# A change to a kernel

A Trainium2 kernel in raw Bass. Each change is traced through the code before it is run; then its result is given, and at the end why.

## The inputs

From the reference program:

~~~python
D_MODEL = 1024
BATCH = 1
SEQ = 512
DEPTH = 2
MIX_WIDTH = D_MODEL
A_HEADS = 4
A_HEAD_DIM = MIX_WIDTH // 2 // A_HEADS
A_WIDTH = A_HEADS * A_HEAD_DIM
B_HEADS = 4
B_HEAD_DIM = MIX_WIDTH // 2 // B_HEADS
B_WIDTH = B_HEADS * B_HEAD_DIM
IN_AB = A_WIDTH + 2 * B_WIDTH
CONV_WIDTH = 31
POOL_WINDOWS = (2, 4, 8, 16)
C_GROUPS = len(POOL_WINDOWS)
C_GROUP_DIM = D_MODEL // C_GROUPS
D_FF = int(math.ceil((8 * D_MODEL / 3) / 256) * 256)
N_EVEN = (DEPTH + 1) // 2
N_ODD = DEPTH // 2
RMS_EPS = 1e-6
LN_EPS = 1e-5
GRID_W = 64
CTX_LEN = 256
N_MIXERS = 2
BLOCK = 128
WINDOW = 128
HEAD_DIM = 64
A_HEADS_2 = D_MODEL // HEAD_DIM
A_KV_HEADS = max(1, A_HEADS_2 // 8)
B_HEADS_2 = D_MODEL // (2 * HEAD_DIM)
D_FF_2 = 4 * D_MODEL
N_MOD = 6
ROPE_BASE = 10000.0
SUBLN_EPS = 1e-5
NEG_INF = -1e30
DEEPNORM_ALPHA = (2 * DEPTH) ** 0.25
DEEPNORM_BETA = (8 * DEPTH) ** -0.25
N_A_LAYERS = (DEPTH + 1) // 2
N_B_LAYERS = DEPTH // 2
_drawn_inputs = setup_inputs
def setup_inputs(seed=0):
    out = dict(first_inputs(seed))
    for name, value in second_inputs(seed + 1).items():
        if name != "x":
            out[name + "_2"] = value
    return out
def setup_inputs(seed=0):
    import zlib
    import numpy as np
    out = dict(_drawn_inputs(seed))
    spreads = {}
    factors = {'conv_b': 3.7,
     'conv_ln_b': 7.282,
     'ctx_2': 3.409,
     'b_ada_2': 3.13,
     'a_wq_2': 5.403,
     'a_wk_2': 5.316,
     'a_sink_2': 8.0,
     'b_lq1_2': 64.0,
     'b_lk1_2': 64.0,
     'b_lq2_2': 8.0,
     'b_lk2_2': 64.0,
     'b_subln_g_2': 8.0}
    for name, (base, spread) in spreads.items():
        noise = np.random.default_rng([zlib.crc32(name.encode()), seed]).standard_normal(out[name].shape)
        drawn = base * np.exp(spread * noise) if base else spread * noise
        out[name] = __import__('jax').numpy.asarray(drawn.astype(out[name].dtype))
    for name, factor in factors.items():
        out[name] = (out[name] * factor).astype(out[name].dtype)
    return out
~~~

## The kernel

This version passes the check below. Parts that the changes do not touch are left out, as marked.

~~~python
import math
from contextlib import ExitStack
import numpy as np
import concourse.bass as bass
import concourse.mybir as mybir
F32 = mybir.dt.float32
F32R = mybir.dt.float32r
BF16 = mybir.dt.bfloat16
ALU = mybir.AluOpType
ACT = mybir.ActivationFunctionType
AX_X = mybir.AxisListType.X
P = 128
D = 1024
KT = D // P
T = 512
C = 256
TT = T + C
BLK = 2048
HALF = BLK // 2
RING = 3
QT = T // P
NTT = TT // P
DH = 64
# ... lines 24 to 33 left out
N_MOD = 6
ADA_PAIRS = N_MOD * D // 512
RMS_EPS = 1e-6
LN_EPS = 1e-5
N_SMALL = 3
ALPHA = 4.0 ** 0.25
LAM_INIT = 0.8 - 0.6 * math.exp(-0.3)
SCALE = DH ** -0.5
NEG = -1e30
# ... lines 43 to 50 stand in the diff
B_WOUT = B_WIN + 6
FF_BLOCKS = 5 * FF_IT + 2
B_FF = [B_WOUT + 4, B_WOUT + 4 + FF_BLOCKS + 1]
B_POOL = B_FF[0] + FF_BLOCKS
B_KV = B_FF[1] + FF_BLOCKS
B_WQA = B_KV + 2
B_WOA = B_WQA + 4
ML_BLOCKS = 2 * ML_IT
B_ML0 = B_WOA + 4
# ... lines 60 to 62 left out
N_BLOCKS = B_ML1 + ML_BLOCKS
B_ML = [B_ML0, B_ML1]
_cols = {}
# ... lines 66 to 72 left out
    _cols[_name] = (_n, _n + _w)
    _n += _w
N_VEC = _n
def build(nc, ins, out):
    ctx = ExitStack()
    with ctx:
        def sb(name, shape, dt=F32):
            return ctx.enter_context(nc.sbuf_tensor(name, shape, dt))
# ... lines 81 to 114 left out
        def sem(name):
            name = shared.get(name, (name, 0))[0]
            if name not in sems:
                sems[name] = ctx.enter_context(nc.semaphore(name))
            return sems[name]
        def when(name, count):
            return sem(name), count + shared.get(name, (name, 0))[1]
        def block_used(b):
            return when("w_used", 2 * b + 2)
        X = sb("X", [P, KT, TT])
# ... lines 125 to 128 left out
        wlo = nc.alloc_sbuf_tensor_at("wlo", [P, RING, BLK], F32R, offset=nc.sbuf_base - 4 * RING * BLK)
        tmp = sb("tmp", [P, 4, TT])
        std = sb("std", [P, TT])
        std_r = nc.alloc_sbuf_tensor_at("std_r", [P, TT], F32R, offset=nc.sbuf_base - 4 * TT)
        rstd = sb("rstd", [P, TT])
        rstd_r = nc.alloc_sbuf_tensor_at("rstd_r", [P, TT], F32R, offset=nc.sbuf_base - 4 * TT)
        vec = sb("vec", [P, N_VEC])
        ident = sb("ident", [P, P])
        ones = sb("ones", [P, P])
        epsr = sb("epsr", [P, 3])
        modT = sb("modT", [P, 2, N_MOD * KT, 2])
        s1 = sb("s1", [P, 4, KT, 2])
        s2 = sb("s2", [P, 4, KT, 2])
        rg = sb("rg", [P, 4, KT])
        rb = sb("rb", [P, 4, KT])
# ... lines 144 to 150 stand in the diff
        arena_at = nc.sbuf_base - 4 * ARENA
        def carve(at, *shape):
            n = int(np.prod(shape))
            assert at + n <= ARENA, (at, shape)
            a = arena[:, at:at + n]
            if len(shape) == 2:
                a = a.rearrange("p (a b) -> p a b", a=shape[0])
            if len(shape) == 3:
                a = a.rearrange("p (a b c) -> p a b c", a=shape[0], b=shape[1])
            return a, at + n
        hhi = nc.alloc_sbuf_tensor_at("hhi", [P, 3, 2, TT], F32R, offset=arena_at)
        hlo = nc.alloc_sbuf_tensor_at("hlo", [P, 3, 2, TT], F32R, offset=arena_at + 4 * 6 * TT)
        H_END = 12 * TT
        c4 = nc.alloc_sbuf_tensor_at("c4", [P, KT, P], F32R, offset=arena_at + 4 * (ARENA - KT * P))
        modin, MODIN_END = carve(H_END, 2, TT)
        dft, at = carve(0, 2, QT, T)
        upad, at = carve(at, 4, UP)
        conv, at = carve(at, 4, T)
        pf, at = carve(at, 4, T)
        zz, at = carve(at, 2, QT * 256)
        csd, at = carve(at, 256)
        fmap, at = carve(at, 4 * P)
        csm, at = carve(at, 4, 256)
        assert at <= ARENA - KT * P
        hp, at = carve(0, KT, HPAD)
        pa, at = carve(at, 2, HPAD)
        pb, at = carve(at, 2, HPAD)
        assert at <= H_END
        icnt, at = carve(MODIN_END, 4, T)
        arow, at = carve(at, 2, 256)
        arow = arow[0:4]
        assert at <= ARENA - KT * P
        O, O_END = carve(0, KT, TT)
        cosq, at = carve(MODIN_END, T)
        sinq, at = carve(at, T)
        masks, base = carve(at, 2, P)
# ... lines 187 to 193 stand in the diff
        kd, at = carve(base, 2, TT)
        vA, at = carve(at, NTT, P)
        q01 = nc.alloc_sbuf_tensor_at("q01", [P, 2, TT], F32R, offset=arena_at + 4 * H_END)
        q23 = nc.alloc_sbuf_tensor_at("q23", [P, 2, TT], F32R, offset=arena_at + 4 * at)
        assert at + 2 * TT <= ARENA
        qs = [q01[:, 0, :], q01[:, 1, :], q23[:, 0, :], q23[:, 1, :]]
        rot = tmp[:, 0:2, :]
        swapB = tmp[:, 2:4, 0:T]
        probB = [tmp[:, 0, :], tmp[:, 2, :], std[:, :]]
        probB2 = [tmp[:, 1, :], tmp[:, 3, :]]
        aT, at = carve(O_END, NTT, T)
        assert at <= H_END
        vB, at = carve(H_END, NTT, 256)
        assert at == MODIN_END
        q0 = nc.alloc_sbuf_tensor_at("q0", [P, KT, TT], F32R, offset=arena_at)
        at = base - 2 * P
# ... lines 210 to 215 left out
        psf = ps[:, :, :].rearrange("p b n -> p (b n)")
        def window(n):
            return (max(0, n - 1), min(QT, n + 2)) if n < QT else (0, 0)
        def keys(n):
            return [*range(*window(n)), *range(QT, NTT)]
# ... lines 221 to 227 left out
        def _(sp):
            def load_small(name, dst):
                sp.dma_start(dst, ins[name]).then_inc(sem("small"), 16)
            def load(b, slot, half):
                sp.dma_start(raw[:, slot, half * HALF:(half + 1) * HALF],
                             ins["stream"][b, :, half * HALF:(half + 1) * HALF]).then_inc(sem(f"raw{slot}{half}"), 16)
            for h in range(2):
                sp.dma_start(X[:, 4 * h:4 * h + 4, 0:T], ins["xT"][:, 4 * h:4 * h + 4, :]).then_inc(sem(f"x{h}"), 16)
            sp.dma_start(vec[:, :], ins["vec"]).then_inc(sem("vec"), 16)
# ... lines 237 to 243 left out
            sp.dma_start(ident[:, :], ins["ident"]).then_inc(sem("tables"), 16)
            sp.dma_start(X[:, :, T:TT], ins["ctxT"]).then_inc(sem("tables"), 16)
            with sp.Fori(1, N_BLOCKS // RING) as i:
                for s in range(RING):
                    for half in range(2):
                        sp.wait_ge(*when("w_used", 2 * RING * i + (2 * (s - RING) + half + 1)))
                        load(RING * i + s, s, half)
            for b in range(N_BLOCKS // RING * RING, N_BLOCKS):
                for half in range(2):
                    sp.wait_ge(*when("w_used", 2 * (b - RING) + half + 1))
                    load(b, b % RING, half)
            for h in range(2):
                sp.wait_ge(*when("l4_res", 4 * h + 4))
                sp.dma_start(out[:, 4 * h:4 * h + 4, :], X[:, 4 * h:4 * h + 4, 0:T]).then_inc(sem("stored"), 16)
            sp.wait_ge(*when("stored", 32))
        @block.gpsimd
        def _(pool):
            def split(s, half, loaded, nth):
                part = slice(half * HALF, (half + 1) * HALF)
                pool.wait_ge(*when(f"raw{s}{half}", loaded))
                pool.sem_inc(sem("w_turn"), 1)
# ... lines 265 to 274 stand in the diff
        @block.tensor
        def _(pe):
            def product(dst, cols, b, off, rhs, k, kn):
                mm = None
                for w, part in ((whi, 0), (whi, 1), (wlo, 0)):
                    for c, (c0, n) in enumerate(cols):
                        mm = pe.matmul(dst[c], w[:, b % RING, off:off + P], rhs(k, part, c0, n),
                                       start=(k == 0 and w is whi and part == 0), stop=(k == kn - 1 and w is wlo))
                return mm
            def a_rhs(k, part, c0, n):
                return (Ahi, Alo)[part][:, k, c0:c0 + n]
            def h_rhs(slot):
                return lambda k, part, c0, n: (hhi, hlo)[part][:, slot, k, c0:c0 + n]
# ... lines 288 to 372 left out
            for h in range(4):
# ... lines 374 to 376 left out
                pe.matmul(ps[:, h, :], ones[:, :], tmp[:, h, 0:T], start=True, stop=True).then_inc(sem("cvar"), 1)
# ... lines 378 to 402 left out
            def swiglu(f, name, ready):
                B0 = B_FF[f]
                def up(i, b, at):
                    for part in range(2):
                        ada(b + 2 * part, (at + 2 * part) % RING, part)
                        pe.wait_ge(*when(f"{name}_silu" if part == 0 else f"{name}_mul", 2 * i))
# ... lines 409 to 440 left out
            for g in range(4):
# ... lines 442 to 444 left out
                for m in range(2):
# ... lines 446 to 448 left out
                    for k in range(2):
                        mm = product([ps[:, 4 + j % 4, :]], X_ONLY, B_POOL, g // 2 * HALF + k * 512 + g % 2 * 256 + m * P,
                                     lambda k, part, c0, n: a_rhs(2 * g + k, part, c0, n), k, 2)
# ... lines 452 to 455 left out
            columns("kvA_done", [(B_KV, B_KV)], X_CTX, [[ps[:, 4, :], ps[:, 5, 0:C]], [ps[:, 6, :], ps[:, 7, 0:C]]], "n5_out")
            pe.wait_ge(*when("w_split", 2 * B_KV + 4))
            for k in range(KT):
                mm = product([ps[:, 0, :], ps[:, 1, 0:C]], X_CTX, B_KV + 1, k * 256, a_rhs, k, KT)
            mm.then_inc(sem("w_used"), 2)
            pe.wait_ge(*when("kvA_evac", 3))
            for t in range(NTT):
                mm = pe.transpose(psf[:, 4 * 512 + t * P:4 * 512 + (t + 1) * P], vT[:, t * P:(t + 1) * P], ident[:, :])
# ... lines 464 to 470 stand in the diff
                if last > first:
                    a = mid - (last - first) * P
                    ends = [k for k in (first, last - 1) if k != n]
                    for part in (kh, kl):
                        pe.matmul(psf[:, a:mid], q, part[:, first * P:last * P], start=(part is kh), stop=False,
                                  skip_group_check=True)
                    for k in ends:
                        at = a + (k - first) * P
# ... lines 479 to 495 stand in the diff
                ks = keys(n)
                for t, k in enumerate(ks):
# ... lines 498 to 519 stand in the diff
            def mlp(l, name, cols, ready):
                B0 = B_ML[l]
                slots = 4 // len(cols)
                dsts = [[ps[:, j * len(cols) + c, 0:n] for c, (_, n) in enumerate(cols)] for j in range(2)]
                def up(i, b, at, ready=None):
                    columns(f"{name}_up", [(b, at)], cols, dsts, ready)
                def down(i, b, at, slot):
                    pe.wait_ge(*when(f"{name}_h", 2 * i + 2))
                    for m in range(KT):
                        down_job(name, i, b, at, m, h_rhs(slot), cols, slots)
                up(0, B0, B0, ready)
                with pe.Fori(0, (ML_IT - 1) // 3) as p:
# ... lines 532 to 541 left out
            def diff_turn(u, unit):
                pe.wait_ge(*when("pB", unit + 1))
                pe.wait_ge(*when("aT", unit + 1))
# ... lines 545 to 548 left out
            def diff_values(hh, unit, nth):
                pe.wait_ge(*when("aT", unit + 2))
# ... lines 551 to 556 left out
            pe.sem_inc(sem("turnB"), 3)
            pe.sem_inc(sem("oB_done"), 1)
# ... lines 559 to 598 left out
            for h in range(8):
# ... lines 600 to 602 left out
                pe.matmul(ps[:, 4 + h % 4, :], ones[:, :], tmp[:, h % 4, 0:T], start=True, stop=True).then_inc(sem("oB_ms"), 1)
# ... lines 604 to 608 left out
        def _(act):
            def copy(dst, src, scale=1.0):
                return act.activation(dst, src, ACT.Copy, scale=scale)
            def norm_squares(name, src, ready, before, each, width):
                for k in range(KT):
# ... lines 614 to 619 left out
                    act.activation(tmp[:, k % 4, 0:width], src[:, k, 0:width], ACT.Square).then_inc(sem(f"{name}_sq"), 1)
            def norm_std(name, bank, cols, eps):
                act.wait_ge(*when(f"{name}_sum", KT))
                for c, (c0, n) in enumerate(cols):
                    act.activation(std[:, c0:c0 + n], ps[:, bank + c, 0:n], ACT.Sqrt, scale=1.0 / D,
                                   bias=epsr[:, eps:eps + 1]).then_inc(sem(f"{name}_std"), 1)
            def split_hi(name, src, ready, each, width):
                for k in range(KT):
                    act.wait_ge(*when(ready, each * (k + 1)))
                    copy(Ahi[:, k, 0:width], src(k)).then_inc(sem(f"{name}_hi"), 1)
# ... lines 630 to 642 left out
            def layernorm(name, cols, bank, use):
# ... lines 644 to 648 left out
                for k in range(KT):
                    act.wait_ge(*when(f"{name}_y", k + 1))
                    bias = v("ln2_b", KT + k) if use is None else rb[:, use, k:k + 1]
                    act.activation(X[:, k, 0:width], X[:, k, 0:width], ACT.Identity, bias=bias).then_inc(sem(f"{name}_res"), 1)
# ... lines 653 to 655 left out
            act.activation(lamt[:, 2:4], lamt[:, 0:2], ACT.Exp).then_inc(sem("lam"), 1)
            for t, j in enumerate((2, 3, 6, 7)):
# ... lines 658 to 661 left out
                act.activation(tmp[:, t, 0:T], ps[:, j, :], ACT.Sigmoid).then_inc(sem("sig"), 1)
            act.wait_ge(*when("csm_done", 1))
            for c in range(2):
                copy(csm[:, :, c * P:(c + 1) * P], ps[:, 4 + c, :].rearrange("p (h e) -> p h e", h=HEADS_A)).then_inc(sem("csm"), 1)
            for h in range(HEADS_A):
# ... lines 667 to 671 left out
                copy(pf[:, h, :], ps[:, h, :]).then_inc(sem("pf"), 1)
            def fourier_mid(h):
# ... lines 674 to 677 left out
                copy(zz[:, h % 2, :], psf[:, zb:zb + 1024]).then_inc(sem("z"), 1)
            def fourier_out(h):
                act.wait_ge(*when("y_done", h + 1))
                copy(Ahi[:, h, 0:T], ps[:, h, :]).then_inc(sem("mix_hi"), 1)
# ... lines 682 to 691 left out
            copy(c4[:, :, 0:2], csil[:, :, :]).then_inc(sem("c4"), 1)
            for h in range(4):
                act.wait_ge(*when("cd", h + 1))
                act.activation(tmp[:, h, 0:T], conv[:, h, :], ACT.Square).then_inc(sem("csq"), 1)
            for h in range(4):
                act.wait_ge(*when("cvar", h + 1))
                act.activation(pf[:, h, :], ps[:, h, :], ACT.Sqrt, scale=1.0 / P, bias=epsr[:, 1:2]).then_inc(sem("cstd"), 1)
            for h in range(4):
                act.wait_ge(*when("cy", h + 1))
                act.activation(tmp[:, h, 0:T], conv[:, h, :], ACT.Silu, bias=v("conv_ln_b", h)).then_inc(sem("csilu"), 1)
            for h in range(4):
                act.wait_ge(*when("csilu", h + 1))
                copy(Ahi[:, 4 + h, 0:T], tmp[:, h, 0:T]).then_inc(sem("mix_hi"), 1)
            def swiglu(f, name):
                B0 = B_FF[f]
                def rows(b_a, gap):
                    for e in range(2):
                        act.wait_ge(*block_used(b_a + gap * e))
                        copy(arow[:, e, :], ps[0:4, 6 + e, 0:256]).then_inc(sem(f"{name}_arow"), 1)
                def step(i, b, slot, first):
                    rows(b, 1 if first else 2)
                    for j in range(2):
                        if j:
                            act.wait_ge(*block_used(b + 2 if first else b + 1))
# ... lines 716 to 719 left out
                        act.activation(tmp[:, 2 + j, 0:T], ps[:, j, :], ACT.Silu).then_inc(sem(f"{name}_silu"), 1)
                    for j in range(2):
                        act.wait_ge(*when(f"{name}_mul", 2 * i + j + 1))
                        copy(hhi[:, slot, j, 0:T], tmp[:, j, 0:T]).then_inc(sem(f"{name}_hi"), 1)
# ... lines 724 to 734 left out
            for k in range(KT):
                act.wait_ge(*when("pool_y", k // 2 + 1))
                copy(Ahi[:, k, 0:T], tmp[:, k % 4, 0:T]).then_inc(sem("pool_hi"), 1)
# ... lines 738 to 748 left out
            copy(maskb[:, 0, :], ident[:, :]).then_inc(sem("maskb"), 1)
            copy(maskb[:, 1:3, :], masks).then_inc(sem("maskb"), 1)
            for j in range(2):
# ... lines 752 to 756 left out
                copy(kd[:, j, T:TT], ps[:, bank + 1, 0:C])
                swap_halves(swapA, j, ps[:, bank, :], 1.0).then_inc(sem("kvA_swap"), 1)
            act.wait_ge(*block_used(B_KV + 1))
            copy(vT[:, 0:T], ps[:, 0, :])
            copy(vT[:, T:TT], ps[:, 1, 0:C]).then_inc(sem("kvA_evac"), 1)
            for j in range(8):
                if j % 2:
                    act.wait_ge(*block_used(B_WQA + j // 2))
                else:
                    act.wait_ge(*when("qA_done", j // 2 + 1))
                bank = 2 * (j % 4)
                copy(O[:, j, T:TT], ps[:, bank + 1, 0:C], SCALE)
                if j < 2:
                    act.wait_ge(*when("kvA_evac", 3))
# ... lines 771 to 777 stand in the diff
                    half = slice(DH * (h % 2), DH * (h % 2) + DH)
                    copy(qs[h][half], O[half, bass.ds(4 * g + (2 * e + h // 2), 1), :].rearrange("p a t -> p (a t)")).then_inc(sem("qs_hi"), 1)
                act.wait_ge(*when("qA_evac", 8))
# ... lines 781 to 808 stand in the diff
                copy(Ahi[:, k, :], O[:, k, :]).then_inc(sem("OA_hi"), 1)
            layernorm("l1", X_CTX, 2, 1)
            def mlp(l, name, cols):
                B0 = B_ML[l]
                width = sum(n for _, n in cols)
                def step(i, b_u, slot, first):
                    for j in range(2):
                        if j:
# ... lines 817 to 819 left out
                        if not first:
                            act.wait_ge(*when(f"{name}_mul", 2 * i + j - 1))
                        for c, (c0, n) in enumerate(cols):
                            mm = act.activation(tmp[:, 2 + j, c0:c0 + n], ps[:, j * len(cols) + c, 0:n], ACT.Relu)
                        mm.then_inc(sem(f"{name}_relu"), 1)
                    for j in range(2):
                        act.wait_ge(*when(f"{name}_mul", 2 * i + j + 1))
                        copy(hhi[:, slot, j, 0:width], tmp[:, j, 0:width]).then_inc(sem(f"{name}_hi"), 1)
# ... lines 828 to 833 left out
            act.sem_inc(sem("aT"), 1)
            act.sem_inc(sem("vB"), 2)
            act.sem_inc(sem("sB_free"), 2)
            with act.Fori(0, 4) as st:
# ... lines 838 to 854 left out
                def key_swap(m):
# ... lines 856 to 861 left out
                    copy(rot[:, m, T:TT], ps[:, 7, 0:C]).then_inc(sem("qkB_free1"), 1)
# ... lines 863 to 872 left out
                for t in range(NTT):
# ... lines 874 to 877 left out
                    copy(vB[:, t, :], ps[:, 4 + t % 2, 0:256]).then_inc(sem("vB"), 1)
                for u in range(10):
                    if 1 <= u < 9:
                        act.wait_ge(*when("denB", 16 * st + 2 * u - 1))
                        p0 = probB[(u - 1) % 3]
                        copy(p0, p0, sm[:, (u - 1) % 4, 4:5]).then_inc(sem("p0B"), 1)
                    if u < 8:
                        act.wait_ge(*when("turnB", 8 * st + u + (2 if u < 2 else 1)))
                        for t in range(2):
# ... lines 887 to 889 left out
                            act.activation((probB2[u % 2] if t else probB[u % 3]), psf[:, a:a + TT], ACT.Exp, bias=c[:, t:t + 1],
                                           accum_out=c[:, 2 + t:3 + t]).then_inc(sem("sB_free"), 1)
                    if u >= 2:
# ... lines 893 to 895 left out
                        copy(aT[:, :, n * P:(n + 1) * P],
                             psf[:, 4 * 512:4 * 512 + TT].rearrange("p (t q) -> p t q", t=NTT)).then_inc(sem("aT"), 1)
            for i in range(12):
                if i < 8:
                    act.wait_ge(*when("oB_t", 2 * i + 2))
                    act.activation(tmp[:, i % 4, 0:T], tmp[:, i % 4, 0:T], ACT.Square).then_inc(sem("oB_sq"), 1)
                if 0 <= i - 2 < 8:
# ... lines 903 to 906 left out
                    act.activation(aT[:, h % 2, :], ps[:, 4 + h % 4, :], ACT.Sqrt, scale=1.0 / P,
                                   bias=epsr[:, 2:3]).then_inc(sem("oB_std"), 1)
                if i >= 4:
                    h = i - 4
                    act.wait_ge(*when("oB_r", 3 * h + 3))
                    copy(Ahi[:, h, 0:T], O[:, h, 0:T]).then_inc(sem("OB_hi"), 1)
# ... lines 913 to 916 left out
        def _(dve):
            def split_lo(out_sem, hi_sem, k, src, width):
                dve.wait_ge(*when(hi_sem, k + 1))
                dve.tensor_tensor(Alo[:, k, 0:width], src, Ahi[:, k, 0:width], ALU.subtract).then_inc(sem(out_sem), 1)
            def norm_rstd(name, n_std, width):
                dve.wait_ge(*when(f"{name}_std", n_std))
                dve.reciprocal(rstd[:, 0:width], std[:, 0:width]).then_inc(sem(f"{name}_rstd"), 1)
# ... lines 924 to 927 left out
            def rms(name, g):
                norm_rstd(name, 1, T)
                for k in range(KT + 1):
                    if k < KT:
                        scaled(name, k, g, tmp[:, k % 4, 0:T]).then_inc(sem(f"{name}_y"), 1)
                    if k >= 1:
                        split_lo(f"{name}_out", f"{name}_hi", k - 1, tmp[:, (k - 1) % 4, 0:T], T)
            def modulated(name, k, use, c, c0, n):
                if k >= 2 and c == 0:
                    dve.wait_ge(*when(f"{name}_out", k - 1))
                dve.scalar_tensor_tensor(out=modin[:, k % 2, c0:c0 + n], in0=X[:, k, c0:c0 + n], scalar=s1[:, use, k, c:c + 1],
                                         in1=rstd[:, c0:c0 + n], op0=ALU.mult, op1=ALU.mult).then_inc(sem(f"{name}_m"), 1)
# ... lines 940 to 946 left out
            def layernorm(name, cols, bank, use):
                width = sum(n for _, n in cols)
                dve.wait_ge(*when(f"{name}_mu", 1))
                for k in range(KT):
                    for c, (c0, n) in enumerate(cols):
                        dve.scalar_tensor_tensor(out=X[:, k, c0:c0 + n], in0=ps[:, bank + c, 0:n], scalar=-1.0 / D,
                                                 in1=X[:, k, c0:c0 + n], op0=ALU.mult, op1=ALU.add).then_inc(sem(f"{name}_d"), 1)
# ... lines 954 to 1031 left out
            def swiglu(f, name):
                B0 = B_FF[f]
                dve.sem_inc(sem(f"{name}_dfree"), 8)
                def mods(pair):
                    dve.wait_ge(*when(f"{name}_sel", pair + 1))
                    a = _cols["b_ada"][0] + f * 2 * N_MOD * KT
                    dve.tensor_tensor(modT[:, f, bass.ds(4 * pair, 4), :].rearrange("p k s -> p (k s)"), ps[:, 6, 0:8],
                                      vec[:, bass.ds(8 * pair + a, 8)], ALU.add).then_inc(sem(f"{name}_ada"), 1)
                def hidden(i, b_u, j, first=False):
# ... lines 1041 to 1047 left out
                    dve.tensor_tensor(tmp[:, j, 0:T], ps[:, 2 + j, :], tmp[:, 2 + j, 0:T], ALU.mult).then_inc(sem(f"{name}_mul"), 1)
                def hidden_lo(i, slot, j):
                    dve.wait_ge(*when(f"{name}_hi", 2 * i + j + 1))
                    dve.tensor_tensor(hlo[:, slot, j, 0:T], tmp[:, j, 0:T], hhi[:, slot, j, 0:T],
                                      ALU.subtract).then_inc(sem(f"{name}_h"), 1)
                def add_down(i, b_d, m):
# ... lines 1054 to 1058 left out
                    dve.tensor_tensor(X[:, m, 0:T], ps[:, 4 + m % 2, :], X[:, m, 0:T], ALU.add).then_inc(sem(f"{name}_dfree"), 1)
# ... lines 1060 to 1089 left out
            for g in range(5):
                if g < 4:
# ... lines 1092 to 1095 left out
                    for d in range(g + 1):
# ... lines 1097 to 1100 left out
                        dve.tensor_tensor(dst[:, :, 0:width], src[:, :, 0:width], src[:, :, 1 << d:(1 << d) + width],
                                          ALU.add).then_inc(sem("win"), 1)
# ... lines 1103 to 1105 left out
                    other = (pb, pa)[g % 2]
                    dve.wait_ge(*when("win", n_win))
                    for m in range(2):
                        dve.tensor_tensor(other[:, m, 0:T], src[:, m, start:start + T], icnt[:, g, :], ALU.mult).then_inc(sem("win"), 1)
# ... lines 1110 to 1113 left out
                    dve.tensor_tensor(tmp[:, 2 * (g % 2):2 * (g % 2) + 2, 0:T], other[:, :, 0:T],
                                      hp[:, 2 * g:2 * g + 2, PADP:PADP + T], ALU.subtract).then_inc(sem("pool_y"), 1)
# ... lines 1116 to 1120 left out
            for j in range(8):
# ... lines 1122 to 1125 left out
                dve.scalar_tensor_tensor(out=X[:, j, 0:T], in0=ps[:, 4 + j % 4, :], scalar=v("pool_scale", j), in1=X[:, j, 0:T],
                                         op0=ALU.mult, op1=ALU.add).then_inc(sem("pool_evac"), 1)
# ... lines 1128 to 1133 left out
            for use, (layer, shift, gain, bias) in enumerate(uses):
                sc = modT[:, layer, (shift + 1) * KT:(shift + 2) * KT, :]
                dve.tensor_scalar(s1[:, use, :, :], sc, 1.0, None, ALU.add).then_inc(sem("mods"), 1)
                dve.tensor_scalar(rg[:, use, :], v(*gain, KT), ALPHA, None, ALU.mult).then_inc(sem("mods"), 1)
                if bias:
                    dve.tensor_scalar(rb[:, use, :], v(*bias, KT), ALPHA, None, ALU.mult).then_inc(sem("mods"), 1)
# ... lines 1140 to 1142 left out
            for use, (layer, shift, gain, bias) in enumerate(uses[1:], 1):
                for src in range(2):
                    dve.tensor_tensor(s2[:, use, :, src], s1[:, use, :, src], v(*bias, KT), ALU.mult).then_inc(sem("mods"), 1)
            dve.wait_ge(*when("mods", 18))
            for use, (layer, shift, gain, bias) in enumerate(uses):
                if bias:
                    dve.tensor_tensor(s2[:, use, :, :], s2[:, use, :, :], modT[:, layer, shift * KT:(shift + 1) * KT, :],
                                      ALU.add).then_inc(sem("mods"), 1)
                for src in range(2 if bias else 1):
                    dve.tensor_tensor(s1[:, use, :, src], s1[:, use, :, src], v(*gain, KT), ALU.mult).then_inc(sem("mods"), 1)
# ... lines 1153 to 1155 left out
            for k in range(KT + 1):
                if k < KT:
                    modulated("n5", k, 0, 0, 0, T)
                    dve.tensor_scalar(modin[:, k % 2, T:TT], X[:, k, T:TT], s1[:, 0, k, 1:2], None, ALU.mult).then_inc(sem("n5_m"), 1)
# ... lines 1160 to 1162 left out
            for k in range(KT):
                dve.tensor_scalar(X[:, k, T:TT], X[:, k, T:TT], ALPHA, None, ALU.mult)
                dve.scalar_tensor_tensor(out=X[:, k, 0:T], in0=X[:, k, 0:T], scalar=rg[:, 0, k:k + 1], in1=rstd[:, 0:T],
                                         op0=ALU.mult, op1=ALU.mult).then_inc(sem("n5_res"), 1)
            def rotate(dst, src, scale, half, plain_sem, rot_sem, out_sem):
                dve.scalar_tensor_tensor(out=dst, in0=src, scalar=scale, in1=cosq, op0=ALU.mult,
                                         op1=ALU.mult).then_inc(sem(plain_sem[0]), 1)
                dve.tensor_tensor(half, half, sinq, ALU.mult).then_inc(sem(rot_sem[0]), 1)
                dve.wait_ge(*when(plain_sem[0], plain_sem[1]))
                dve.wait_ge(*when(rot_sem[0], rot_sem[1]))
                dve.tensor_tensor(dst, dst, half, ALU.add).then_inc(sem(out_sem), 1)
            def move(dst, src):
                return dve.tensor_scalar(dst, src, 1.0, None, ALU.mult)
            for j in range(2):
                dve.wait_ge(*when("kvA_swap", j + 1))
                rotate(kd[:, j, 0:T], ps[:, 4 + 2 * j, :], 1.0, swapA[:, j, :], ("kvA_cos", j + 1), ("kvA_sin", j + 1), "kvA_evac")
            dve.wait_ge(*when("vA_done", 1))
            dve.tensor_copy(vA.rearrange("p t d -> p (t d)"), psf[:, 4 * 512:4 * 512 + TT]).then_inc(sem("vA"), 1)
            for j in range(8):
                dve.wait_ge(*when("qA_swap", j + 1))
                rotate(O[:, j, 0:T], ps[:, 2 * (j % 4), :], SCALE, swapA[:, j % 2, :], ("qA_cos", j + 1), ("qA_sin", j + 1), "qA_evac")
            dve.wait_ge(*when("vA", 1))
            dve.wait_ge(*when("kvA_evac", 3))
            dve.wait_ge(*when("qA_evac", 8))
            dve.sem_inc(sem("oA"), 1)
            with dve.Fori(0, 2) as g:
                def take_query(e, h):
                    half = slice(DH * (h % 2), DH * (h % 2) + DH)
# ... lines 1191 to 1197 stand in the diff
                for h in range(4):
# ... lines 1199 to 1215 stand in the diff
                    four = ps[0:DH, 6, :].rearrange("p (t h q) -> p h t q", t=2, h=2)
# ... lines 1217 to 1240 stand in the diff
            for j in range(8):
                if j % 2:
                    dve.wait_ge(*block_used(B_WOA + j // 2))
                else:
                    dve.wait_ge(*when("woA_done", j // 2 + 1))
                for c, (c0, n) in enumerate(X_CTX):
                    mm = dve.scalar_tensor_tensor(out=X[:, j, c0:c0 + n], in0=ps[:, 2 * (j % 4) + c, 0:n],
                                                  scalar=mod(0, 2, j, c), in1=X[:, j, c0:c0 + n], op0=ALU.mult, op1=ALU.add)
                mm.then_inc(sem("woA_evac"), 1)
            layernorm("l1", X_CTX, 0, 1)
            def mlp(l, name, cols):
                B0 = B_ML[l]
                width = sum(n for _, n in cols)
                dve.sem_inc(sem(f"{name}_dfree"), 8)
                def hidden(i, j, first=False):
# ... lines 1256 to 1259 left out
                    dve.tensor_tensor(tmp[:, j, 0:width], r, r, ALU.mult).then_inc(sem(f"{name}_mul"), 1)
                def hidden_lo(i, slot, j):
                    dve.wait_ge(*when(f"{name}_hi", 2 * i + j + 1))
                    dve.tensor_tensor(hlo[:, slot, j, 0:width], tmp[:, j, 0:width], hhi[:, slot, j, 0:width],
                                      ALU.subtract).then_inc(sem(f"{name}_h"), 1)
# ... lines 1265 to 1293 left out
            dve.sem_inc(sem("qkB_free0"), 1)
            dve.sem_inc(sem("qkB_free1"), 1)
            dve.sem_inc(sem("qkB"), 2)
            dve.sem_inc(sem("oB"), 1)
            with dve.Fori(0, 4) as st:
                def turned(r, bank, scale, free):
                    dve.wait_ge(*when("swB", 4 * st + r + 1))
                    if r >= 2:
                        dve.wait_ge(*when("qkB_lo", 4 * st + r - 1))
                    rotate(rot[:, r % 2, 0:T], ps[:, bank, :], scale, swapB[:, r % 2, :], (f"qkB_free{bank - 6}", 3 * st + free),
                           ("sinB", 4 * st + r + 1), "qkB")
# ... lines 1305 to 1313 left out
                def key_lo(m):
                    dve.wait_ge(*when("qkB_hi", 4 * st + 3 + m))
                    for t in range(2):
                        rows, other = slice(DH * t, DH * t + DH), slice(DH - DH * t, 2 * DH - DH * t)
# ... lines 1318 to 1327 left out
                def divisors(u):
                    unit = 8 * st + u
                    c = sm[:, u % 4, :]
                    dve.wait_ge(*when("sB_free", 2 * unit + 4))
                    dve.reciprocal(c[:, 4:6], c[:, 2:4]).then_inc(sem("denB"), 1)
                    dve.wait_ge(*when("denB", 2 * unit + 1))
                    dve.tensor_tensor(c[:, 6:7], c[:, 5:6], lamt[:, 5:6], ALU.mult).then_inc(sem("denB"), 1)
                def finish(u):
                    unit = 8 * st + u
                    p0, p1 = probB[u % 3], probB2[u % 2]
                    dve.wait_ge(*when("denB", 2 * unit + 2))
                    dve.wait_ge(*when("p0B", unit + 1))
                    dve.scalar_tensor_tensor(out=p0, in0=p1, scalar=sm[:, u % 4, 6:7], in1=p0, op0=ALU.mult,
                                             op1=ALU.add).then_inc(sem("pB"), 1)
                def take_values(hh):
                    head = 2 * st + hh
                    dve.wait_ge(*when("oB_done", head + 2))
                    move(O[:, bass.ds(head, 1), 0:T].rearrange("p a t -> p (a t)"), ps[:, 6, :]).then_inc(sem("oB"), 1)
                for u in range(9):
                    if u >= 1:
                        divisors(u - 1)
                    if u < 8:
                        for t in range(2):
                            a = 2 * t * 512 + P
                            dve.wait_ge(*when("sB", 16 * st + 2 * u + t + 1))
                            dve.tensor_reduce(sm[:, u % 4, t:t + 1], psf[:, a:a + TT], AX_X, ALU.max,
                                              negate=True).then_inc(sem("nmB"), 1)
# ... lines 1355 to 1359 left out
            for i in range(12):
                if i < 8:
# ... lines 1362 to 1365 left out
                    dve.tensor_scalar(tmp[:, i % 4, 0:T], O[:, i, 0:T], SUB_SCALE, SUB_CLAMP, ALU.mult, ALU.min).then_inc(sem("oB_t"), 1)
                    dve.wait_ge(*when("oB_t", 2 * i + 1))
                    dve.tensor_scalar(tmp[:, i % 4, 0:T], tmp[:, i % 4, 0:T], -SUB_CLAMP, None, ALU.max).then_inc(sem("oB_t"), 1)
# ... lines 1369 to 1372 left out
                if 0 <= i - 3 < 8:
                    h = i - 3
                    dve.wait_ge(*when("oB_std", h + 1))
                    dve.reciprocal(aT[:, 4 + h % 2, :], aT[:, h % 2, :]).then_inc(sem("oB_r"), 1)
                    dve.wait_ge(*when("oB_r", 3 * h + 1))
                    dve.wait_ge(*when("oB_flag", h + 1))
                    dve.tensor_tensor(aT[:, 4 + h % 2, :], aT[:, 4 + h % 2, :], aT[:, 2 + h % 2, :], ALU.mult).then_inc(sem("oB_r"), 1)
                    dve.wait_ge(*when("oB_r", 3 * h + 2))
                    dve.scalar_tensor_tensor(out=O[:, h, 0:T], in0=O[:, h, 0:T], scalar=lamt[:, 6:7], in1=aT[:, 4 + h % 2, :],
                                             op0=ALU.mult, op1=ALU.mult).then_inc(sem("oB_r"), 1)
# ... lines 1383 to 1385 left out
            for j in range(8):
# ... lines 1387 to 1390 left out
                dve.scalar_tensor_tensor(out=X[:, j, 0:T], in0=ps[:, j, :], scalar=mod(1, 2, j, 0), in1=X[:, j, 0:T],
                                         op0=ALU.mult, op1=ALU.add).then_inc(sem("woB_evac"), 1)
# ... lines 1393 to 1403 left out
    both = np.stack([np.cos(ang), -np.sin(ang)])
# ... lines 1405 to 1485 left out
~~~

## The check

Each version is built for the chip and then run in the instruction-level simulator with its race detector on. The run must end, and the outputs must be finite and agree with the reference within bounds. A version can fail by a data race, a semaphore race, a deadlock, NaN or inf, wrong values, a read of memory that it has not written, or a refusal by the build. The simulator fills memory that was never written with NaN and refuses most reads of bytes that still belong to an earlier tile.

## Change 1, to the kernel above

~~~diff
--- before.py
+++ after.py
@@ -43,8 +43,12 @@
 SUB_SCALE = 2.0 ** -40
 SUB_CLAMP = 2.0 ** 30
 SUB_OVER = 2.0 ** 48
-UNITS = [(e, n, h) for e in range(2) for n in range(NTT) for h in range(4)]
+Q_TILES = [*range(QT, NTT), *range(QT)]
+UNITS = [(e, n, h) for e in range(2) for n in Q_TILES for h in range(4)]
 N_UNITS = len(UNITS)
+LEAD = 3
+ACT_LAG = 1
+DVE_LAG = 1
 X_ONLY = [(0, T)]
 X_CTX = [(0, T), (T, C)]
 B_WIN = 0
@@ -144,7 +148,7 @@
         csil = sb("csil", [P, KT, 2])
         sel4 = sb("sel4", [4, 2])
         lamt = sb("lamt", [P, 8])
-        sm = sb("sm", [P, 4, 8])
+        sm = sb("sm", [P, 8, 8])
         maskb = sb("maskb", [P, 3, P], BF16)
         ARENA = 16128
         arena = sb("arena", [P, ARENA])
@@ -187,7 +191,7 @@
         swapA = modin[:, :, 0:T]
         vT = tmp[:, 1, :]
         kh, kl = std_r, rstd_r
-        probA = [tmp[:, i, 0:640] for i in (2, 3, 0)]
+        probA = [tmp[:, i, 0:641] for i in (2, 3, 0, 1)]
         ptA, at = carve(O_END, 5, T)
         vcur, at = carve(at, NTT, DH)
         assert at <= H_END
@@ -265,10 +269,20 @@
                 pool.tensor_scalar(whi[:, s, part], raw[:, s, part], 1.0, 1.0, ALU.mult, ALU.mult).then_inc(sem("w_hi"), 1)
                 pool.wait_ge(*when("w_hi", nth))
                 pool.tensor_tensor(wlo[:, s, part], raw[:, s, part], whi[:, s, part], ALU.subtract).then_inc(sem("w_split"), 1)
-            with pool.Fori(0, N_BLOCKS // RING) as i:
-                for s in range(RING):
-                    for half in range(2):
-                        split(s, half, 16 * i + 16, 2 * RING * i + (2 * s + half + 1))
+            def split_rings(first, end):
+                with pool.Fori(first, end) as i:
+                    for s in range(RING):
+                        for half in range(2):
+                            split(s, half, 16 * i + 16, 2 * RING * i + (2 * s + half + 1))
+            split_rings(0, -(-B_WOA // RING))
+            with pool.Fori(0, 2) as g:
+                for u in range(N_UNITS):
+                    e, n, h = UNITS[u]
+                    pool.wait_ge(*when("denA", N_UNITS * g + u + 1))
+                    pool.sem_inc(sem("pool_turn"), 1)
+                    prob = probA[u % 4][:, 0:len(keys(n)) * P]
+                    pool.tensor_scalar(prob, prob, sm[:, u % 8, 2:3], 1.0, ALU.mult, ALU.mult).then_inc(sem("pA"), 1)
+            split_rings(-(-B_WOA // RING), N_BLOCKS // RING)
             for b in range(N_BLOCKS // RING * RING, N_BLOCKS):
                 for half in range(2):
                     split(b % RING, half, 16 * (b // RING) + 16, 2 * b + half + 1)
@@ -464,7 +478,7 @@
             mm.then_inc(sem("vA_done"), 1)
             pe.wait_ge(*when("vA", 1))
             dense("qA", B_WQA, X_CTX, None)
-            def window_scores(u, h, n):
+            def window_scores(u, g, e, h, n):
                 q = qs[h][:, n * P:(n + 1) * P]
                 mid = 2 * (u % 2) * 512 + 512
                 first, last = window(n)
@@ -479,17 +493,22 @@
                         pe.matmul(psf[:, at:at + P], maskb[:, 0, :], maskb[:, 1 if k < n else 2, :], start=False,
                                   stop=(k == ends[-1]), skip_group_check=True)
                 for part in (kh, kl):
-                    mm = pe.matmul(psf[:, mid:mid + C], q, part[:, T:TT], start=(part is kh), stop=(part is kl))
-                return mm
+                    pe.matmul(psf[:, mid:mid + C], q, part[:, T:TT], start=(part is kh), stop=(part is kl))
+                sink = vec[:, bass.ds(8 * g + (_cols["sink"][0] + 4 * e + h), 1)]
+                return pe.matmul(psf[:, mid + C:mid + C + 1], ident[:, :], sink, start=True, stop=True)
+            def turned(u, t):
+                at = (4 + u % 2) * 512 + t * P if t < 4 else 7 * 512
+                return psf[:, at:at + P]
             def window_turn(u, n, unit):
                 pe.wait_ge(*when("pA", unit + 1))
                 pe.wait_ge(*when("ptA", unit + 1))
                 for t in range(len(keys(n))):
-                    mm = pe.transpose(psf[:, 4 * 512 + t * P:4 * 512 + (t + 1) * P], probA[u % 3][:, t * P:(t + 1) * P],
-                                      ident[:, :])
+                    if t == 4:
+                        pe.wait_ge(*when("ptA", unit + 2))
+                    mm = pe.transpose(turned(u, t), probA[u % 4][:, t * P:(t + 1) * P], ident[:, :])
                 mm.then_inc(sem("turnA"), 1)
             def window_values(n, unit, nth, g, nth_of_head):
-                pe.wait_ge(*when("ptA", unit + 2))
+                pe.wait_ge(*when("ptA", unit + 3))
                 pe.wait_ge(*when("oA", nth + 1))
                 if nth_of_head == 0:
                     pe.wait_ge(*when("vcur", g + 1))
@@ -498,22 +517,23 @@
                     mm = pe.matmul(ps[0:DH, 6, :], vcur[:, k, :], ptA[:, t, :], start=(t == 0), stop=(t == len(ks) - 1))
                 mm.then_inc(sem("oA_done"), 1)
             pe.wait_ge(*when("maskb", 2))
-            pe.sem_inc(sem("turnA"), 3)
+            pe.sem_inc(sem("turnA"), 4)
             pe.sem_inc(sem("oA_done"), 1)
             with pe.Fori(0, 2) as g:
                 pe.wait_ge(*when("ks", g + 1))
-                for u in range(N_UNITS + 3):
+                for u in range(N_UNITS + LEAD + 1):
                     unit = N_UNITS * g + u
                     if u < N_UNITS:
                         e, n, h = UNITS[u]
-                        if n == 0:
+                        if n == Q_TILES[0]:
                             pe.wait_ge(*when("qs", 8 * g + 4 * e + h + 1))
                         pe.wait_ge(*when("sA_free", unit + 1))
-                        window_scores(u, h, n).then_inc(sem("sA"), 1)
-                    if 2 <= u < N_UNITS + 2:
-                        window_turn(u - 2, UNITS[u - 2][1], unit - 2)
-                    if u >= 3 and UNITS[u - 3][2] == 3:
-                        window_values(UNITS[u - 3][1], unit - 3, N_UNITS // 4 * g + (u - 3) // 4, g, (u - 3) // 4)
+                        window_scores(u, g, e, h, n).then_inc(sem("sA"), 1)
+                    if LEAD <= u < N_UNITS + LEAD:
+                        window_turn(u - LEAD, UNITS[u - LEAD][1], unit - LEAD)
+                    v_u = u - LEAD - 1
+                    if v_u >= 0 and UNITS[v_u][2] == 3:
+                        window_values(UNITS[v_u][1], unit - LEAD - 1, N_UNITS // 4 * g + v_u // 4, g, v_u // 4)
             dense("woA", B_WOA, X_CTX, "OA_split")
             pe.wait_ge(*when("woA_evac", 5))
             layernorm("l1", X_CTX, "woA_evac", 0)
@@ -771,7 +791,7 @@
                 else:
                     act.wait_ge(*when("qA_evac", j - 1))
                 swap_halves(swapA, j % 2, ps[:, bank, :], SCALE).then_inc(sem("qA_swap"), 1)
-            act.sem_inc(sem("ptA"), 1)
+            act.sem_inc(sem("ptA"), 2)
             act.sem_inc(sem("sA_free"), 2)
             with act.Fori(0, 2) as g:
                 def take_query(e, h):
@@ -781,28 +801,32 @@
                 copy(kh[:, :], kd[:, bass.ds(g, 1), :].rearrange("p a t -> p (a t)")).then_inc(sem("ks_hi"), 1)
                 for h in range(4):
                     take_query(0, h)
-                for u in range(N_UNITS + 2):
+                def take_turned(u):
+                    e, n, h = UNITS[u]
+                    nk = len(keys(n))
+                    four = (4 + u % 2) * 512
+                    act.wait_ge(*when("turnA", N_UNITS * g + u + 5))
+                    act.wait_ge(*when("oA_done", N_UNITS // 4 * g + u // 4 + 1))
+                    if nk > 4:
+                        copy(ptA[:, 4, h * P:(h + 1) * P], psf[:, 7 * 512:7 * 512 + P])
+                        nk = 4
+                    copy(ptA[:, 0:nk, h * P:(h + 1) * P],
+                         psf[:, four:four + nk * P].rearrange("p (t q) -> p t q", t=nk)).then_inc(sem("ptA"), 1)
+                for u in range(N_UNITS + LEAD + ACT_LAG):
+                    if u >= LEAD + ACT_LAG:
+                        take_turned(u - LEAD - ACT_LAG)
                     if u < N_UNITS:
                         e, n, h = UNITS[u]
                         unit = N_UNITS * g + u
                         W = len(keys(n)) * P
                         a = 2 * (u % 2) * 512 + 512 + C - W
-                        c = sm[:, u % 4, :]
-                        sink = vec[:, bass.ds(8 * g + (_cols["sink"][0] + 4 * e + h), 1)]
+                        c = sm[:, u % 8, :]
                         act.wait_ge(*when("nmA", unit + 1))
                         act.wait_ge(*when("turnA", unit + 1))
-                        act.activation(probA[u % 3][:, 0:W], psf[:, a:a + W], ACT.Exp, bias=c[:, 1:2],
-                                       accum_out=c[:, 2:3]).then_inc(sem("sA_free"), 1)
-                        act.activation(c[:, 3:4], sink, ACT.Exp, bias=c[:, 1:2]).then_inc(sem("esA"), 1)
-                        if e == 0 and n == NTT - 1:
+                        act.activation(probA[u % 4][:, 0:W + 1], psf[:, a:a + W + 1], ACT.Exp, bias=c[:, 0:1],
+                                       accum_out=c[:, 1:2]).then_inc(sem("sA_free"), 1)
+                        if e == 0 and n == Q_TILES[-1]:
                             take_query(1, h)
-                    if u >= 2:
-                        e, n, h = UNITS[u - 2]
-                        nk = len(keys(n))
-                        act.wait_ge(*when("turnA", N_UNITS * g + u - 2 + 4))
-                        act.wait_ge(*when("oA_done", N_UNITS // 4 * g + (u - 2) // 4 + 1))
-                        copy(ptA[:, 0:nk, h * P:(h + 1) * P],
-                             psf[:, 4 * 512:4 * 512 + nk * P].rearrange("p (t q) -> p t q", t=nk)).then_inc(sem("ptA"), 1)
             for k in range(KT):
                 if k == 0:
                     act.wait_ge(*when("oA", 25))
@@ -1191,7 +1215,7 @@
                     other = slice(DH - DH * (h % 2), 2 * DH - DH * (h % 2))
                     dve.wait_ge(*when("qs_hi", 8 * g + (4 * e + h + 1)))
                     dve.tensor_tensor(qs[h][other], O[half, bass.ds(4 * g + (2 * e + h // 2), 1), :].rearrange("p a t -> p (a t)"),
-                                      qs[h][half], ALU.subtract).then_inc(sem("qs"), 1)
+                                       qs[h][half], ALU.subtract).then_inc(sem("qs"), 1)
                 dve.wait_ge(*when("ks_hi", g + 1))
                 dve.tensor_tensor(kl[:, :], kd[:, bass.ds(g, 1), :].rearrange("p a t -> p (a t)"), kh[:, :],
                                   ALU.subtract).then_inc(sem("ks"), 1)
@@ -1199,17 +1223,6 @@
                     take_query(0, h)
                 dve.wait_ge(*when("oA_done", N_UNITS // 4 * g + 1))
                 move(vcur, vA[:, :, bass.ds(DH * g, DH)]).then_inc(sem("vcur"), 1)
-                def finish(u):
-                    unit = N_UNITS * g + u
-                    c = sm[:, u % 4, :]
-                    dve.wait_ge(*when("esA", unit + 1))
-                    dve.wait_ge(*when("sA_free", unit + 3))
-                    dve.tensor_tensor(c[:, 4:5], c[:, 2:3], c[:, 3:4], ALU.add).then_inc(sem("denA"), 1)
-                    dve.wait_ge(*when("denA", 2 * unit + 1))
-                    dve.reciprocal(c[:, 5:6], c[:, 4:5]).then_inc(sem("denA"), 1)
-                    dve.wait_ge(*when("denA", 2 * unit + 2))
-                    prob = probA[u % 3][:, 0:len(keys(UNITS[u][1])) * P]
-                    dve.tensor_scalar(prob, prob, c[:, 5:6], None, ALU.mult).then_inc(sem("pA"), 1)
                 def take_values(u):
                     e, n, _ = UNITS[u]
                     dve.wait_ge(*when("oA_done", N_UNITS // 4 * g + u // 4 + 2))
@@ -1217,24 +1230,24 @@
                     for h in range(2):
                         mm = move(O[DH * h:DH * h + DH, bass.ds(4 * g + 2 * e, 2), n * P:(n + 1) * P], four[:, h])
                     mm.then_inc(sem("oA"), 1)
-                for u in range(N_UNITS + 4):
+                for u in range(N_UNITS + LEAD + 2):
                     if u < N_UNITS:
                         e, n, h = UNITS[u]
                         unit = N_UNITS * g + u
                         W = len(keys(n)) * P
                         a = 2 * (u % 2) * 512 + 512 + C - W
-                        c = sm[:, u % 4, :]
-                        sink = vec[:, bass.ds(8 * g + (_cols["sink"][0] + 4 * e + h), 1)]
                         dve.wait_ge(*when("sA", unit + 1))
-                        dve.tensor_reduce(c[:, 0:1], psf[:, a:a + W], AX_X, ALU.max).then_inc(sem("mxA"), 1)
-                        dve.wait_ge(*when("mxA", unit + 1))
-                        dve.tensor_scalar(c[:, 1:2], c[:, 0:1], sink, -1.0, ALU.max, ALU.mult).then_inc(sem("nmA"), 1)
-                    if 1 <= u < N_UNITS + 1:
-                        finish(u - 1)
-                    if u < N_UNITS and e == 0 and n == NTT - 1:
-                        take_query(1, h)
-                    if u >= 4 and UNITS[u - 4][2] == 3:
-                        take_values(u - 4)
+                        dve.tensor_reduce(sm[:, u % 8, 0:1], psf[:, a:a + W + 1], AX_X, ALU.max,
+                                          negate=True).then_inc(sem("nmA"), 1)
+                        if e == 0 and n == Q_TILES[-1]:
+                            take_query(1, h)
+                    if DVE_LAG <= u < N_UNITS + DVE_LAG:
+                        c = sm[:, (u - DVE_LAG) % 8, :]
+                        dve.wait_ge(*when("sA_free", N_UNITS * g + u - DVE_LAG + 3))
+                        dve.reciprocal(c[:, 2:3], c[:, 1:2]).then_inc(sem("denA"), 1)
+                    v_u = u - LEAD - 2
+                    if v_u >= 0 and UNITS[v_u][2] == 3:
+                        take_values(v_u)
             for k in range(KT):
                 split_lo("OA_split", "OA_hi", k, O[:, k, :], TT)
             dve.wait_ge(*when("n5_res", KT))
~~~

### Trace

1. Hunks in order.
- Constants: `Q_TILES = [4,5,0,1,2,3]`, `LEAD=3`, both lags 1.
- `sm` grows to [P,8,8].
- `probA` becomes four 641-wide slots: tmp 2, 3, 0, 1.
- Pool: weight splitting is cut at ceil(B_WOA/3). Between the parts, 96 in-place multiplies of `probA` wait on `denA` and raise `pA`; `pool_turn` is new.
- PE: a sink column at mid+256 (bank 1 or 3). Transposes go to bank 4+u%2, the fifth to bank 7. `turnA` starts at 4, and the waits and lags change.
- ACT: `ptA` starts at 2, `take_turned` runs at lag 4, one Exp covers W+1 columns, `esA` is gone.
- DVE: negated max, a reciprocal at lag 1, `finish` and `mxA` gone, `take_values` at lag 5.

2. Shapes. Keys number 2 for n=4,5; 4 for n=0,3; 5 for n=1,2. W is 256, 512 or 640, so W+1 ≤ 641 fits a 768-wide tmp row. With a = mid+256-W, the range a..mid+256 is contiguous in `psf`. At n=1, u even: a=128, mid=512, sink column 768, in bank 1. Every column read is written: window from a to mid, context 512..767, sink 768.

3. Sink matmul. Does `start=True` in bank 1 harm the context sums? It clears bits, not data, and the context group ended with `stop=(part is kl)`. Nothing accumulates there again before the next `part is kh` start. `ident` times a [P,1] fp32 column gives that column, with the old index 8g+4e+h. It is the returned matmul, so `sA` fires after all the others; matmuls complete in program order. The PE read of `vec` has no direct wait on its load. PE waits on `qs` from DVE, whose earlier instructions use `vec` columns; DVE's own wait for that load is in left-out lines.

4. Softmax. The reduce gives -max including the sink, as bias `c[:,0:1]`. The Exp sums W+1 terms into c1, equal to the old sum plus exp(sink-max). The reciprocal goes to c2 and Pool scales only W columns. The values agree with the old formula.

5. Score ring. `sA_free` starts at 2. PE waits for unit+1, meaning Exp(unit-2), which itself followed reduce(unit-2) through `nmA`. Unit 0 needs 1, unit 47 needs 48. Scores of opposite parity use other banks.

6. Prob ring. `turnA` is 4+k+1 after turn k. Exp(unit) waits unit+1, so turn(unit-4) is done: the matching four-slot distance. Slot 3 is tmp 1, the old `vT`. Could unit 3, whose wait the initial 4 meets, overwrite `vT` early? ACT also waits `nmA`; DVE reached that only after `vA_done`, which follows the transposes that read `vT`. Closed.

7. Pool handoff. `denA` rises once per unit; DVE waited `sA_free` ≥ unit+3, exactly Exp(unit). Pool therefore sees both prob and c2. PE waits `pA` ≥ unit+1, raised by Pool's write. No other incrementer of `denA` or `pA` is printed. The operands are SBUF fp32 with a [P,1] scalar, without PSUM, legal for GpSimd. Each core stays in its own partitions. `pool_turn` has no waiter.

8. `sm` reuse at distance 8. Recip(u) writes c2 after Exp(u), which implies turn(u-4), hence Pool(u-4), hence Pool's read at u-8. Exp(u) writes c1 after turn(u-4), whose `pA` followed recip(u-4), so recip(u-8) too. DVE's c0 write follows its own `sA_free` wait for the unit eight back. 48 is divisible by 2, 4 and 8, so slots carry over g.

9. Turned banks. `ptA` is 2+k+1 after take k. Turn(unit) waits unit+1: take(unit-2), same bank parity. At t==4, unit+2 means take(unit-1), protecting bank 7. ACT reads bank 7 first without an increment and puts it on the next copy; ScalarE is strict FIFO, so the later copy's completion covers both. Values wait unit+3, take(unit) itself, with all four heads. Bank 6 is separate and held by `oA`. Bank 7's last earlier reader, the qA context copy on ACT, precedes `ks_hi`, `ks` and the scores.

10. `ptA` buffer. take(4q) waits `oA_done` ≥ 12g+q+1, values of quartet q-1. PE issues those at u=4q+3; ACT takes 4q at index 4q+4. Turn(4q), issued before those values, needs at most take(4q-1), which needs only quartet q-2. No cycle.

11. Progress elsewhere. At u=4 ACT needs turn(0), at PE u=3, needing Pool(0), needing recip(0) at DVE u=1. In the middle, DVE u=20 waits for `qs_hi` before recip(19). ACT needs take(16), Exp(20); turn(16) at PE u=19 needs recip(16), DVE u=17. Quartet-3 values at PE u=19 need take_values of quartet 2, DVE u=16. All are behind. Last trips: PE turn 47 at u=50, values at 51; ACT take 47 at 51; DVE take_values at 52. `oA` ends at 25, as `OA_hi` expects.

12. Query reload. `take_query(1,h)` at n=3 follows Exp of the last e=0 unit of that head, so its scores are read. DVE follows `qs_hi`. PE's first e=1 tile is n=4 and waits `qs`. Results overwrite only O heads already copied.

13. Pool and the weight stream. Could the first splitting part block on blocks past B_WOA? The highest block is at most B_WOA+1; its load needs block ≤ B_WOA-2, a WQA block used before attention. The rest resumes after unit 95, which needs no further weights. The nth formulas continue across the cut.

14. Space. `sm` adds 128 bytes per partition. The complete sum needs left-out allocations. The left-out `shared` table, which can offset counts, would matter if it built on the final value of `denA`, `turnA` or `ptA`; nothing printed shows that.

15. Weighing. No fault follows from the printed lines. The riskiest new access is Pool's in-place scaling of `probA`, closed by `denA` before it and `pe.wait_ge(*when("pA", unit + 1))` after it. Bank 7 is next, closed by the `ptA` unit+2 wait. The version is expected to pass, with residual risk in the unseen semaphore table.

Verdict before the run: it passes the check (chance of passing: 83 in 100).

### Result

The version passed the check.

## Why change 1 passed

A near version failed with a data race:

~~~text
RaceCondition: Serialization hazard (Pool instruction with Q7 core 4 writing SBUF partitions 64-79 then Pool instruction with Q7 core 0 writing SBUF partitions 64-79): the earlier instruction is Pool instruction #576 and engine Pool is only synchronized with Pool instructions through #575 when the current instruction issues; two Q7 cores both reading, or both writing, the same 16 SBUF partitions at the same time can corrupt data and hang the Pool engine (seen on trn2 hardware). Make the Pool engine wait for the earlier instruction's completion before it issues the current one.
Earlier instruction:
[cut]
~~~

From that version to this one:

~~~diff
--- before.py
+++ after.py
@@ -277,13 +277,4 @@
             split_rings(0, -(-B_WOA // RING))
             with pool.Fori(0, 2) as g:
-                def take_query(e, h):
-                    half = slice(DH * (h % 2), DH * (h % 2) + DH)
-                    other = slice(DH - DH * (h % 2), 2 * DH - DH * (h % 2))
-                    pool.wait_ge(*when("qs_hi", 8 * g + (4 * e + h + 1)))
-                    pool.sem_inc(sem("pool_turn"), 1)
-                    pool.tensor_tensor(qs[h][other], O[half, bass.ds(4 * g + (2 * e + h // 2), 1), :].rearrange("p a t -> p (a t)"),
-                                       qs[h][half], ALU.subtract).then_inc(sem("qs"), 1)
-                for h in range(4):
-                    take_query(0, h)
                 for u in range(N_UNITS):
                     e, n, h = UNITS[u]
@@ -292,6 +283,4 @@
                     prob = probA[u % 4][:, 0:len(keys(n)) * P]
                     pool.tensor_scalar(prob, prob, sm[:, u % 8, 2:3], 1.0, ALU.mult, ALU.mult).then_inc(sem("pA"), 1)
-                    if e == 0 and n == Q_TILES[-1]:
-                        take_query(1, h)
             split_rings(-(-B_WOA // RING), N_BLOCKS // RING)
             for b in range(N_BLOCKS // RING * RING, N_BLOCKS):
@@ -1222,7 +1211,15 @@
             dve.sem_inc(sem("oA"), 1)
             with dve.Fori(0, 2) as g:
+                def take_query(e, h):
+                    half = slice(DH * (h % 2), DH * (h % 2) + DH)
+                    other = slice(DH - DH * (h % 2), 2 * DH - DH * (h % 2))
+                    dve.wait_ge(*when("qs_hi", 8 * g + (4 * e + h + 1)))
+                    dve.tensor_tensor(qs[h][other], O[half, bass.ds(4 * g + (2 * e + h // 2), 1), :].rearrange("p a t -> p (a t)"),
+                                       qs[h][half], ALU.subtract).then_inc(sem("qs"), 1)
                 dve.wait_ge(*when("ks_hi", g + 1))
                 dve.tensor_tensor(kl[:, :], kd[:, bass.ds(g, 1), :].rearrange("p a t -> p (a t)"), kh[:, :],
                                   ALU.subtract).then_inc(sem("ks"), 1)
+                for h in range(4):
+                    take_query(0, h)
                 dve.wait_ge(*when("oA_done", N_UNITS // 4 * g + 1))
                 move(vcur, vA[:, :, bass.ds(DH * g, DH)]).then_inc(sem("vcur"), 1)
@@ -1243,4 +1240,6 @@
                         dve.tensor_reduce(sm[:, u % 8, 0:1], psf[:, a:a + W + 1], AX_X, ALU.max,
                                           negate=True).then_inc(sem("nmA"), 1)
+                        if e == 0 and n == Q_TILES[-1]:
+                            take_query(1, h)
                     if DVE_LAG <= u < N_UNITS + DVE_LAG:
                         c = sm[:, (u - DVE_LAG) % 8, :]
~~~

The riskiest part is the new Pool work between the two `split_rings` calls. Pool does not wait for one split's `wlo` write (`w_split`) before the next split's `whi` write (it waits there only for the `raw` load), nor on `pA` between two scalings. That is safe because the instructions of such a pair touch different bytes and each printed Pool compute operand (`raw`, `whi`, `wlo`, `prob`, `sm[:, u % 8, 2:3]`) starts at partition 0 and spans 128. Each Q7 core thus meets only its own partitions again. `denA` orders `prob` and the reciprocal before Pool, and `pe.wait_ge(*when("pA", unit + 1))` orders the transposes after it.

The near version put `take_query` on Pool. For even `h`, `qs[h][other]` starts at partition 64. Cores are counted from the operand's start, so core 0 writes 64-79, which core 4 writes in a full-width instruction. The `qs_hi` wait between them does not wait for the earlier Pool instruction's completion. The message does not name the pair: likely #576 is the last `wlo` subtract, since waiting on `w_hi` synchronizes only through the instruction before it, and the later one is `take_query(0, 0)`. `take_query(1, h)` after a scaling has the same gap (not run alone). In the passing version `take_query` runs on DVE, which has no Q7 cores. The rule comes from the message; the Trainium skill's GPSIMD reference says likewise that consecutive Pool instructions are no barrier between cores.

On a chip. No chip run of this version is shown, and a pass in the simulator leaves that open.

The trace in hindsight. The forecast was right. Step 7 decided it: it orders Pool through `denA` and `pA` and notes that each core stays in its own partitions, the property the near version lost. It did not spell out that the adjacent Pool split instructions also start at partition 0. The counts in steps 5, 6, 9, 10 and 11 recompute correctly, including `oA` ending at 25. Step 14 left the `shared` table and the space total open, and step 3 left the `vec` load to unseen lines; the pass settles these, the table and the load for the simulator only.

To carry over. When compute is moved onto Pool, compare the start partition of each new operand with those of the neighbouring Pool instructions. If the starts differ, the partitions overlap and both operands are read or both written, require a wait on the earlier instruction's completion or an explicit drain.
